# A change to a kernel

A Trainium2 kernel in raw Bass. Each change is traced through the code before it is run; then its result is given, and at the end why.

## The inputs

From the reference program:

~~~python
D_MODEL = 1024
BATCH = 1
SEQ = 256
DEPTH = 1
HEAD_DIM = 64
GRID_W = 64
NA_HEADS = 8
NA_KH = 8
NA_KW = 16
DIL_CONFIGS = ((128, 1), (512, 4), (2048, 16))
DIL_HEADS_PER_GROUP = 4
DIL_HEADS = DIL_HEADS_PER_GROUP * len(DIL_CONFIGS)
DIL_QBLOCK = 64
ROT_DIM = HEAD_DIM // 4
ROPE_THETA = 500000.0
D_FF = -(-8 * D_MODEL // (3 * 256)) * 256
EPS = 1e-6
NEG_INF = -1e30
WA = NA_HEADS * HEAD_DIM
WB = DIL_HEADS * HEAD_DIM
WB_OUT = DIL_HEADS_PER_GROUP * HEAD_DIM
W_IN = 3 * WA + 3 * WB + 2 * D_MODEL
f32 = jnp.float32
DEPTH_2 = 2
D_FF_2 = 2816
CONV_K = 4
SSM_EXPAND = 2
SSM_INNER = SSM_EXPAND * D_MODEL
SSM_HEAD_DIM = 64
SSM_HEADS = SSM_INNER // SSM_HEAD_DIM
SSM_GROUPS = 4
SSM_STATE = 128
SSM_CONV_DIM = SSM_INNER + 2 * SSM_GROUPS * SSM_STATE
SSM_CHUNK = 128
DN_HEADS = 8
DN_HEAD_K = 128
DN_HEAD_V = 128
DN_K_DIM = DN_HEADS * DN_HEAD_K
DN_V_DIM = DN_HEADS * DN_HEAD_V
DN_CONV_DIM = 2 * DN_K_DIM + DN_V_DIM
DN_CHUNK = 64
IN_DIM = sum(IN_SPLIT_SIZES)
def setup_inputs(seed=0):
    out = dict(first_inputs(seed))
    for name, value in second_inputs(seed + 1).items():
        if name != "x":
            out[name + "_2"] = value
    return out
def setup_inputs(seed=0):
    import zlib
    import numpy as np
    out = dict(_drawn_inputs(seed))
    spreads = {}
    factors = {'g_norm1': 8.0,
     'b_gate': 8.0,
     'g_qa': 8.0,
     'g_ka': 8.0,
     'g_qb': 8.0,
     'g_kb': 8.0,
     'rpb': 8.0,
     'ffn1_norm_2': 4.05,
     'ssm_conv_b_2': 3.076,
     'ssm_norm_2': 19.801,
     'dn_norm_2': 30.022,
     'ffn2_norm_2': 5.681,
     'final_norm_2': 8.712,
     'g_norm2': 3.449}
    for name, (base, spread) in spreads.items():
        noise = np.random.default_rng([zlib.crc32(name.encode()), seed]).standard_normal(out[name].shape)
        drawn = base * np.exp(spread * noise) if base else spread * noise
        out[name] = __import__('jax').numpy.asarray(drawn.astype(out[name].dtype))
    for name, factor in factors.items():
        out[name] = (out[name] * factor).astype(out[name].dtype)
    return out
~~~

## The kernel

This version passes the check below. Parts that the changes do not touch are left out, as marked.

~~~python
import concourse.bass as bass
from concourse import mybir
from contextlib import ExitStack
import numpy as np
F32 = mybir.dt.float32
F32R = mybir.dt.float32r
ACT = mybir.ActivationFunctionType
ALU = mybir.AluOpType
AX = mybir.AxisListType
P = 128
S = 256
D = 1024
KT = D // P
HD = 64
# ... lines 15 to 23 left out
NA_HEADS, DIL_SLOTS, DIL_GROUPS = 8, 4, 3
# ... lines 25 to 27 left out
XBC_TILES, QKV_TILES, ZS_TILES, ZD_TILES = 24, 24, 16, 8
CONV_TILES = XBC_TILES + QKV_TILES
# ... lines 30 to 35 left out
PANEL = 2048
RING = 3
PARTS = 2
ROUND = 6
ADA_FIRST, ADA_PANELS = 8, 24
# ... lines 41 to 43 left out
FFN_PANELS = 3 * HID_PAIRS
# ... lines 45 to 47 left out
Q_LAYERS = Q_FFN0 + FFN_PANELS
L_CONV = CONV_TILES // 2
L_ZS, L_ZD, L_GATES = ZS_TILES // 2, ZD_TILES // 2, KT
L_WIDE = L_CONV + L_ZS + L_ZD + L_GATES
L_PROJ, L_WOUT = 12, 4
LQ_FFN1 = 0
LQ_WIDE = LQ_FFN1 + FFN_PANELS
LQ_PROJ = LQ_WIDE + L_WIDE
# ... lines 56 to 64 left out
    at, out = 0, {}
# ... lines 66 to 74 left out
LEVELS = 5
UNITS_DN = 4 * LEVELS
TURNS_DN = 4 + UNITS_DN
# ... lines 78 to 83 left out
PLAIN = range(20, 26)
# ... lines 85 to 89 left out
CONSTS, CONSTS_N = columns([("ident", P), ("cum128", P), ("floor128", P), ("halves", 2), ("ident2", HD), ("pairs", HD),
                            ("levels", LEVELS * HD), ("select", 3 * P)])
ROPES, ROPES_N = columns([("swap", P), ("cos", S), ("sin", S), ("dil", DIL_GROUPS * 2 * S)])
DVE_B1, DVE_LAYER = 256, 512
def build_program(nc, w_stream, ada_stream, x_tok, final_row, pack1, pack2, consts, ropes, na_bias, out_tok):
    with ExitStack() as ctx:
        def sb(name, shape):
            return ctx.enter_context(nc.sbuf_tensor(name, shape, F32))
        def sem(name):
            return ctx.enter_context(nc.semaphore(name))
        ARENA_N = CONV_TILES * S + 10752
        ARENA = sb("ARENA", [P, ARENA_N])
# ... lines 102 to 104 left out
        ring = sb("ring", [P, RING, PANEL])
        H = sb("H", [P, 2, D])
        SQ = sb("SQ", [P, KT * S])
        U = SQ[:, :].rearrange("p (t n) -> p t n", t=KT)
        OUT = SQ[:, :].rearrange("p (t n) -> p t n", t=2)
        def sb_part(name, shape):
            return ctx.enter_context(nc.sbuf_tensor(name, shape, F32R))
        HI, LO = sb_part("HI", [P, PARTS, PANEL]), sb_part("LO", [P, PARTS, PANEL])
        UH, UL = sb_part("UH", [P, KT, S]), sb_part("UL", [P, KT, S])
# ... lines 114 to 117 left out
        CON = sb("CON", [P, CONSTS_N])
# ... lines 119 to 125 left out
        XPAD = sb("XPAD", [P, 2, 2, S + 3])
# ... lines 127 to 139 left out
        BIAS = region(2 * NA_HEADS * S).rearrange("p (m e t n) -> p m e t n", e=2, t=2, n=S)
        ROP = region(ROPES_N)
        SC_AT = taken[0]
        SC = region(2 * 1536).rearrange("p (b n) -> p b n", b=2)
# ... lines 144 to 154 left out
        ADA1 = ARENA[:, 0:ADA_FIRST * PANEL].rearrange("p (b n) -> p b n", b=ADA_FIRST)
# ... lines 156 to 160 left out
        GS = sb("GS", [P, 24])
# ... lines 162 to 205 left out
        bank_pair = [ctx.enter_context(nc.psum_tensor(f"banks{i}", [P, 1024], F32))[:, :].rearrange("p (b n) -> p b n", b=2)
                     for i in range(4)]
        bank = [bank_pair[i // 2][:, i % 2, :] for i in range(8)]
        BLOCKS = [(b, w, j) for j in range(2) for b, w in ((0, 0), (1, 0), (0, 1), (1, 1))]
        def part64(i):
            return slice(HD * i, HD * i + HD)
        def at_block(group, j):
            return slice(P * group + HD * j, P * group + HD * j + HD)
        def inverses(g):
            return TI[:, g, :].rearrange("p (b n) -> p b n", b=2)[:, :, 0:P]
        def inverse_block(b, w, j, g):
            return TI[part64(b ^ w), g, 2 * P * b + HD * j:2 * P * b + HD * j + HD]
        def matrix_block(b, w, j, g):
            return TI[part64(b ^ w), g, 2 * P * b + P + HD * j:2 * P * b + P + HD * j + HD]
        def turned_block(b, w, j, g):
            return TT[part64(b), g, at_block(b ^ w, j)]
# ... lines 222 to 230 stand in the diff
        gu_done, hid_product, hid_turned, hidh_ready = (
# ... lines 232 to 234 left out
        down_done = sem("down_done")
# ... lines 236 to 241 stand in the diff
        out_stored = sem("out_stored")
# ... lines 243 to 245 left out
        rms_ready, nrstd_ready, diag_ready, turned_done, u_ready = (
            sem("rms_ready"), sem("nrstd_ready"), sem("diag_ready"), sem("turned_done"), sem("u_ready"))
        wide_free = sem("wide_free")
# ... lines 249 to 283 left out
        first_ready, turn_done, turn_ready = sem("first_ready"), sem("turn_done"), sem("turn_ready")
        inv_u_done, inv_u_ready, inv_v_done, inv_ready = (
# ... lines 286 to 293 left out
        def con(name):
            return CON[:, CONSTS[name][0]:CONSTS[name][1]]
# ... lines 296 to 301 left out
        def tiles(x, t):
            return x.rearrange("p (t n) -> p t n", t=t)
# ... lines 304 to 309 left out
        FILL_B1_NORM1, FILL_B1_MERGE, FILL_B1_NORM2, FILL_LAYER = 0, 1, 2, 3
        FIRST_BANKS, TURN_BANKS, TURN_BANKS_WOUT = (3, 0, 1, 2), (6, 0, 1, 2), (2, 3, 0, 1)
        DOWNS_B1, DOWNS_LAYER = 2 + 3, 3 + 2 + 3
        block = ctx.enter_context(nc.Block())
        @block.sync
# ... lines 315 to 327 stand in the diff
                    load(r * RING + s, s)
            sp.dma_start(FINAL, final_row).then_inc(final_loaded, 16)
            for j in range(4):
                b, t = j // 2, j % 2
                cols = slice(b * 512, b * 512 + 512)
                sp.wait_ge(out_ready, j + 1)
                sp.dma_start(out_tok[:, t, cols], OUT[:, t, cols]).then_inc(out_stored, 16)
            sp.wait_ge(out_stored, 64)
# ... lines 336 to 349 stand in the diff
                pool.wait_ge(hi_ready, 2 * (q + 1 + panels))
                nc.gpsimd.tensor_tensor(LO[:, q % PARTS, :], ring[:, q % RING, :], HI[:, q % PARTS, :].bitcast(F32),
                                        ALU.subtract).then_inc(lo_ready, 2)
            def split_half(q, h, panels):
                pool.wait_ge(lo_ready, 2 * (q + panels) + h)
                pool.wait_ge(hi_ready, 2 * (q + panels) + h + 1)
                at = slice(h * PANEL // 2, (h + 1) * PANEL // 2)
                nc.gpsimd.tensor_tensor(LO[:, q % PARTS, at], ring[:, q % RING, at], HI[:, q % PARTS, at].bitcast(F32),
                                        ALU.subtract).then_inc(lo_ready, 1)
            split(Q_FFN0 + 1)
            for l in range(LAYERS):
                pool.wait_ge(ul_ready, KT * (FILL_LAYER + 4 * l))
# ... lines 362 to 376 left out
                for g in range(GROUPS):
                    pool.wait_ge(xdt_ready, 8 * l + g + 1)
                    nc.gpsimd.tensor_tensor(tiles(XEND[:, g * 512:(g + 1) * 512], 8),
                                            tiles(XDT[:, 0, g * 512:(g + 1) * 512], 8),
                                            spread(END_A[:, 8 * g:8 * g + 8], HD), ALU.mult).then_inc(xend_ready, 1)
                for i in range(ROW_BUFFERS, 16):
                    pool.wait_ge(seg_ready, 16 * l + i - ROW_BUFFERS + 1)
                    if i - ROW_BUFFERS >= 8:
                        pool.wait_ge(row_exp_ready, 8 * l + i - ROW_BUFFERS - 7)
# ... lines 386 to 396 stand in the diff
                at = slice(h * PANEL // 2, (h + 1) * PANEL // 2)
                return tiles(HI[:, q % PARTS, at], 2), tiles(LO[:, q % PARTS, at], 2)
# ... lines 399 to 403 left out
            def both(parts, f):
                return f(parts[0]), f(parts[1])
            def u_parts(k):
                return UH[:, k, :], UL[:, k, :]
            def turn_rows(n, p, to):
# ... lines 409 to 414 left out
                mm.then_inc(turned_done, 1)
            def scaled_turns(d, banks):
                pe.wait_ge(diag_ready, d + 1)
                for p in range(KT // 2):
                    for e in range(2):
                        for t in range(2):
                            k = 2 * p + e
                            mm = nc.tensor.matmul(bank[banks[p]][:, e * S + t * P:e * S + (t + 1) * P],
                                                  H[:, t, k * P:(k + 1) * P], DIAG[:, t, :], start=True, stop=True)
                    mm.then_inc(turned_done, 1)
            def rows_product(out, left, right, at, start, stop):
                (lh, ll), (rh, rl) = left, right
# ... lines 427 to 433 stand in the diff
                    both_k = [(k, e) for k in (2 * pair, 2 * pair + 1) for e in range(2)]
                    def part(left, k, e, right, start, stop):
# ... lines 436 to 441 stand in the diff
                        part(low, k, e, UH, start=False, stop=False)
                    pe.wait_ge(ul_ready, KT * fill + 2 * pair + 2)
                    for k, e in both_k:
                        mm = part(high, k, e, UL, start=False, stop=(k == KT - 1))
                return mm
            def wide(w, q, rounds, par, fill=None):
                if fill is not None:
                    src = both(panel(q, rounds), lambda x: tiles(x, KT))
                    pe.wait_ge(wide_free, w + 1)
                    both_tiles((bank[4 + par],), src, fill).then_inc(panel_used, 2)
# ... lines 452 to 459 stand in the diff
                    mm = product(bank[4 + par][:, e * S:(e + 1) * S], both(src, lambda x: x[:, k, e * P:(e + 1) * P]),
                                 u_parts(k), start=(k == 0), stop=(k == KT - 1))
                if e == 1:
                    mm.then_inc(panel_used, 2)
            def plain_half(w, q, rounds, par, e):
                if e == 0:
                    pe.wait_ge(panel_loaded[q % RING], 16 * (q // RING + 1) + 16 * (ROUND // RING) * rounds)
                    pe.wait_ge(wide_free, w + 1)
                src = tiles(ring[:, q % RING, :], KT)
# ... lines 469 to 471 left out
                mm.then_inc(*((panel_used, 2) if e == 0 else (lo_ready, 2)))
# ... lines 473 to 477 left out
                return nc.tensor.matmul(out, column.to_broadcast([P, P]), con("ident"), start=True, stop=True)
            def ffn(f, q0, rounds, fill, turns=None):
# ... lines 480 to 518 left out
                def down(i, q, rr, par, first=False, turning=None):
                    pe.wait_ge(hidden_ready, done + i + 1)
                    for e in range(2):
# ... lines 522 to 529 left out
                        mm.then_inc(panel_used, 1)
                        if e == 0 and turning is not None:
                            turn_hidden(*turning)
                def last_down(i, q, rr, par):
                    pe.wait_ge(hidden_ready, done + i + 1)
                    halves = [half_panel(q, e, rr) for e in range(2)]
                    for b in range(2):
                        for t in range(2):
# ... lines 538 to 541 left out
                            mm.then_inc(*((down_done, 1) if 2 * b + t < 3 else (panel_used, 2)))
# ... lines 543 to 550 left out
                gate_up(10, q0 + 29, rounds, 4)
                down(9, q0 + 31, rounds, 1, turning=(10, 0))
# ... lines 553 to 559 stand in the diff
                    src = tiles(ADA2[:, n % 2, :], KT)
                if n == ADA_FIRST:
                    pe.wait_ge(ada_taken, 1)
                for k in range(KT):
                    group = slice(k % 4 * 32, k % 4 * 32 + 32)
                    mm = nc.tensor.matmul(bank[6][group, 0:S], CPAD[:, k, 31 - n:63 - n], src[:, k, :],
# ... lines 566 to 568 left out
            def ada_columns(batch):
                pe.wait_ge(ada_taken, batch + 1)
                for e in range(2):
                    mm = nc.tensor.matmul(bank[7 - batch][:, 256 + 32 * e:288 + 32 * e], ADA_SUM[:, e * P:(e + 1) * P],
                                          FOLD, start=True, stop=True)
# ... lines 574 to 584 stand in the diff
                pe.wait_ge(hsq_ready, pr + 1)
# ... lines 586 to 591 left out
                                          SQ[:, sq:sq + S], start=(s == 0), stop=(s == (1 if first else 2)))
# ... lines 593 to 598 stand in the diff
                    pe.wait_ge(scored, NA_UNITS)
# ... lines 600 to 616 left out
            def b1_half(q, e):
# ... lines 618 to 620 left out
                src = both(panel(q), lambda x: tiles(x, KT))
# ... lines 622 to 631 left out
            def turn(u):
                if u < NA_UNITS:
                    pe.wait_ge(scaled_ready, u + 1)
                    src, at = SC[:, u % 2, :], (0, S)
                else:
                    d, g = (u - NA_UNITS) // DIL_GROUPS, (u - NA_UNITS) % DIL_GROUPS
                    pe.wait_ge(scaled_ready, NA_UNITS + d + 1)
                    src, at = SC[:, d % 2, :], (g * S, (DIL_GROUPS + g) * S)
# ... lines 640 to 682 left out
            def gate_rows(i, at):
# ... lines 684 to 686 left out
                    pe.wait_ge(gate_rows_ready, 2)
# ... lines 688 to 694 stand in the diff
                head_sums(q - 1)
                ada_rows(ADA_FIRST + q)
# ... lines 697 to 699 left out
            ada_rows(ADA_FIRST + 5)
# ... lines 701 to 758 left out
            for i in range(2):
                src = both(panel(Q_PROJ1 + i), lambda x: tiles(x, 4))
# ... lines 761 to 767 left out
            src = both(panel(Q_PROJ1 + 2), lambda x: tiles(x, 2))
# ... lines 769 to 794 left out
            with pe.Fori(0, LAYERS) as l:
                rounds = l * L_ROUNDS
                fill = FILL_LAYER + 4 * l
                w0 = WIDE0 + L_WIDE * l
# ... lines 799 to 846 left out
                    mm = nc.tensor.transpose(bank[7][:, g * P:(g + 1) * P], CONV[:, B_TILE + g, 0:P], con("ident"))
# ... lines 848 to 898 left out
                        mm = nc.tensor.matmul(bank[banks[g]][:, 0:S], con("ident")[own, 32 * g + c:32 * g + c + 1].to_broadcast([32, P]),
                                              rows[own, :], start=True, stop=True)
# ... lines 901 to 911 left out
                def qk_spread(c):
                    pe.wait_ge(qkr_ready, 2 * l + c // 2 + 1)
                    if c:
                        pe.wait_ge(qk_ready, 4 * l + c)
# ... lines 916 to 924 stand in the diff
                        group_sum((j - 3) // 2)
# ... lines 926 to 969 left out
                def first_turn(g):
# ... lines 971 to 977 left out
                    else:
                        pe.wait_ge(turn_ready, TURNS_DN * l + g - 1)
# ... lines 980 to 984 left out
                    for b, w, j in BLOCKS:
                        e = 2 * w + j
                        mm = nc.tensor.matmul(to[part64(b ^ w), b, P + HD * j:P + HD * j + HD], con("ident")[part64(b), part64(b)],
                                              MT[part64(b), g, e * P + HD * b:e * P + HD * b + HD], start=True, stop=True)
                    for w in range(2):
                        for j in range(2):
                            e = 2 * w + j
# ... lines 992 to 1031 stand in the diff
                                              con("ident")[part64(b ^ w), part64(b ^ w)], start=True, stop=True)
                    mm.then_inc(turn_done, 1)
                def last_u(g):
                    if g == 0:
                        pe.wait_ge(inv_ready, UNITS_DN * (l + 1) - 3)
                        pe.wait_ge(inv_u_ready, UNITS_DN * (l + 1))
                    elif g == 1:
                        pe.wait_ge(inv_ready, UNITS_DN * (l + 1))
# ... lines 1040 to 1047 left out
                def last_v(g):
                    pe.wait_ge(last_u_ready, 4 * l + g + 1)
                    if g < 2:
                        pe.wait_ge(turn_ready, TURNS_DN * (l + 1))
# ... lines 1052 to 1115 left out
                for g in range(4):
# ... lines 1117 to 1128 stand in the diff
                last_u(1)
# ... lines 1130 to 1166 left out
                for c in range(4):
# ... lines 1168 to 1173 left out
                    for half in range(2):
                        src = both(panel(Q_LAYERS + LQ_PROJ + 3 * c + half, rounds), lambda x: tiles(x, KT))
# ... lines 1176 to 1185 left out
                    src = both(panel(Q_LAYERS + LQ_PROJ + 3 * c + 2, rounds), lambda x: tiles(x, KT))
# ... lines 1187 to 1195 left out
        def _(act):
# ... lines 1197 to 1200 left out
            def split_half(q, h, rounds=0):
                act.wait_ge(panel_loaded[q % RING], 16 * (q // RING + 1) + 16 * (ROUND // RING) * rounds)
                if q >= PARTS:
                    act.wait_ge(panel_used, 2 * (q - PARTS + ROUND * rounds) + h + 1)
                at = slice(h * PANEL // 2, (h + 1) * PANEL // 2)
                nc.scalar.activation(HI[:, q % PARTS, at], ring[:, q % RING, at], ACT.Copy).then_inc(hi_ready, 1)
            def split(q, rounds=0):
                split_half(q, 0, rounds)
                split_half(q, 1, rounds)
            def fill_high(counter, before):
                for k in range(KT // 2):
                    act.wait_ge(counter, before(k))
                    nc.scalar.activation(UH[:, 2 * k:2 * k + 2, :], U[:, 2 * k:2 * k + 2, :],
                                         ACT.Copy).then_inc(uh_ready, 2)
# ... lines 1215 to 1295 left out
            load_root()
# ... lines 1297 to 1305 stand in the diff
                                     scale=1.0 / HD).then_inc(hrms_ready, 1)
            def panel_out(q):
                split(q + PARTS)
                kind, i = B1_ORDER[q]
                act.wait_ge(panel_used, 2 * (q + 1))
                if kind == "value":
                    nc.scalar.activation(VT[:, :, i * S:(i + 1) * S], tiles(bank[4 + q % 2][:, :], 2),
                                         ACT.Copy).then_inc(wide_free, 1)
# ... lines 1314 to 1317 left out
                nc.scalar.activation(PROJ[:, at:at + 2, :], tiles(bank[4 + q % 2][:, :], 2), ACT.Copy).then_inc(wide_free, 1)
                if kind == "head":
                    act.wait_ge(wide_free, q + 3)
# ... lines 1321 to 1404 left out
            with act.Fori(0, LAYERS) as l:
                used0 = Q_LAYERS + L_PANELS * l
                rounds = L_ROUNDS * l
                fill = FILL_LAYER + 4 * l
                def ahead(q):
                    split(Q_LAYERS + q + PARTS, rounds)
# ... lines 1411 to 1493 left out
                                         CONV[:, 4 * g:4 * g + 4, :], ACT.Square).then_inc(ysq_ready, 1)
# ... lines 1495 to 1504 stand in the diff
                        act.wait_ge(yg_ready, 8 * l + j - 1)
                    nc.scalar.activation(tiles(ZT[:, j % 2, :], 2), tiles(bank[4 + j % 2][:, :], 2),
                                         ACT.Silu).then_inc(wide_free, 1)
                    if j < SCAN_CONV // 2:
                        for i in range(2):
                            conv_silu(L_CONV - SCAN_CONV + 2 * j + i)
# ... lines 1511 to 1522 left out
                def late_gate(j):
                    q = LQ_WIDE + L_CONV + L_ZS + j
                    ahead(q)
                    act.wait_ge(panel_used, 2 * (used0 + q + 1))
# ... lines 1527 to 1542 left out
                def first_turned(g):
                    act.wait_ge(turn_done, TURNS_DN * l + g + 1)
                    pair = bank_pair[1 if g % 2 == 0 else 3]
# ... lines 1546 to 1655 left out
        def _(dve):
# ... lines 1657 to 1677 left out
            def split_half(q, h, rounds=0):
                dve.wait_ge(hi_ready, 2 * (q + ROUND * rounds) + h + 1)
                at = slice(h * PANEL // 2, (h + 1) * PANEL // 2)
                nc.vector.tensor_tensor(LO[:, q % PARTS, at], ring[:, q % RING, at], HI[:, q % PARTS, at].bitcast(F32),
                                        ALU.subtract).then_inc(lo_ready, 1)
            def split(q, rounds=0):
                dve.wait_ge(hi_ready, 2 * (q + 1 + ROUND * rounds))
                nc.vector.tensor_tensor(LO[:, q % PARTS, :], ring[:, q % RING, :], HI[:, q % PARTS, :].bitcast(F32),
                                        ALU.subtract).then_inc(lo_ready, 2)
# ... lines 1687 to 1700 left out
                    ins = nc.vector.tensor_scalar(DIAG[:, t, :], con("ident"), NRSTD[:, t:t + 1], None, ALU.mult)
# ... lines 1702 to 1718 left out
            def scaled_fill(n, fill, gain, shift=None, banks=TURN_BANKS):
                for p in range(KT // 2):
                    dve.wait_ge(turned_done, 4 * n + p + 1)
                    for e in range(2):
                        k = 2 * p + e
                        nc.vector.tensor_scalar(U[:, k, :], bank[banks[p]][:, e * S:(e + 1) * S], gain[:, k:k + 1],
                                                None if shift is None else shift[:, k:k + 1], ALU.mult,
                                                *(() if shift is None else (ALU.add,))).then_inc(u_ready, 1)
                    if p:
                        fill_low(fill, p - 1)
                fill_low(fill, KT // 2 - 1)
# ... lines 1730 to 1777 left out
            def residual(j, src, scale):
                b, t = j // 2, j % 2
                cols = slice(b * 512, b * 512 + 512)
                if isinstance(scale, float):
                    nc.vector.scalar_tensor_tensor(H[:, t, cols], src, scale, H[:, t, cols],
                                                   ALU.mult, ALU.add).then_inc(residual_ready, 1)
                    return
                need(step(nc.vector.tensor_tensor(RTMP[:, j % 2, :], src, scale[:, cols], ALU.mult)))
                nc.vector.tensor_tensor(H[:, t, cols], H[:, t, cols], RTMP[:, j % 2, :], ALU.add).then_inc(residual_ready, 1)
# ... lines 1787 to 1789 left out
            def ada_take(batch):
                dve.wait_ge(ada_rows_done, (ADA_FIRST, ADA_PANELS)[batch])
                nc.vector.tensor_copy(ADA_SUM[:, :], bank[6][:, 0:S]).then_inc(ada_taken, 1)
            def ada_copy(batch):
                dve.wait_ge(ada_done, batch + 1)
                n = (slice(0, ADA_FIRST), slice(ADA_FIRST, ADA_PANELS))[batch]
                nc.vector.tensor_tensor(mods[:, :, n], tiles(bank[7 - batch][:, 256:320], 2)[:, :, n], b_ada[:, :, n],
                                        ALU.add).then_inc(ada_copied, 1)
# ... lines 1798 to 1818 stand in the diff
                nc.vector.reciprocal(HROOT[:, :], HROOT[:, :]).then_inc(hrstd_ready, 1)
            gains = [GS[:, 16:17]] * 2 + [pk1("g_ka")] * 2 + [GS[:, 17:18]] * 3 + [pk1("g_kb")] * 3
            def head_norm(pr):
                dve.wait_ge(hspread_done, pr // 2 + 1)
                x = PROJ[:, 2 * pr:2 * pr + 2, :]
                nc.vector.scalar_tensor_tensor(x, x, gains[pr], bank_pair[pr % 2][:, :, 0:S],
                                               ALU.mult, ALU.mult).then_inc(hnorm_ready, 1)
            def rotate(pr):
# ... lines 1827 to 1831 left out
                nc.vector.tensor_tensor(x, x, tiles(SQ[:, pr % 4 * 512:pr % 4 * 512 + 512], 2), ALU.add).then_inc(heads_ready, 1)
# ... lines 1833 to 1840 left out
            def na_score(n):
# ... lines 1842 to 1846 left out
                for e in range(2):
                    add = nc.vector.tensor_tensor(SC[:, n % 2, e * S:(e + 1) * S], bank[e][:, 0:S],
# ... lines 1849 to 1852 left out
            def dil_score(d, g):
# ... lines 1854 to 1857 left out
                for e in range(2):
                    at = (e * DIL_GROUPS + g) * S
                    add = nc.vector.tensor_tensor(SC[:, d % 2, at:at + S], bank[e][:, 0:S],
# ... lines 1861 to 1969 left out
            with dve.Fori(0, LAYERS) as l:
# ... lines 1971 to 1974 left out
                fill = FILL_LAYER + 4 * l
                def ahead(q):
                    split(Q_LAYERS + q + PARTS, rounds)
# ... lines 1978 to 2016 left out
                def convolve(j, b):
                    steps = 16 + 192 * l + 8 * j
                    dve.wait_ge(wide_free, WIDE0 + L_WIDE * l + j + 3)
                    for tap in (3, 2, 1, 0):
                        for e2 in range(2):
                            acc, src = conv_out[:, j, e2 * S:(e2 + 1) * S], XPAD[:, b, e2, tap:tap + S]
# ... lines 2023 to 2029 left out
                def convolve_tile(j, b, e2):
# ... lines 2031 to 2033 left out
                    for n, tap in enumerate((2, 1, 0)):
                        src, wt = XPAD[:, b, e2, tap:tap + S], w3[:, j, 4 * e2 + tap:4 * e2 + tap + 1]
# ... lines 2036 to 2072 left out
                def scan_out(m):
# ... lines 2074 to 2076 left out
                    for e2 in range(4):
                        x_ = CONV[:, 4 * g + e2, tok]
                        ins = nc.vector.scalar_tensor_tensor(x_, x_, pk2("ssm_d", 4 * g + e2),
                                                             bank[2 + m % 2][:, e2 * P:(e2 + 1) * P], ALU.mult, ALU.add)
                    ins.then_inc(y_taken, 1)
                for i in range(16):
                    mix(i)
                    if i % 2 == 0 and i >= 2:
                        scan_out(i // 2 - 1)
# ... lines 2086 to 2095 stand in the diff
                    rms = GRMS[:, GROUP_SLOT[g], :]
                    need(step(nc.vector.reciprocal(rms, rms)))
# ... lines 2098 to 2110 left out
                def qk_norm(c):
                    dve.wait_ge(qkb_done, 4 * l + c + 1)
                    for g in range(4):
# ... lines 2114 to 2124 stand in the diff
                    nc.vector.tensor_tensor(x_, x_, tiles(ZT[:, j % 2, :], 2), ALU.mult).then_inc(yg_ready, 1)
# ... lines 2126 to 2168 left out
                def inverse_masked(n):
                    dve.wait_ge(inv_u_done, UNITS_DN * l + n + 1)
                    if n >= 2:
                        dve.wait_ge(inv_v_done, UNITS_DN * l + n - 1)
                    v = n // 4
                    mask = con("levels")[:, v * HD:(v + 1) * HD]
                    nc.vector.tensor_tensor(UB[:, n % 2, 0:2 * P].rearrange("p (r j n) -> p r j n", r=2, j=2),
                                            bank_pair[0][:, :, 0:P].rearrange("p r (j n) -> p r j n", j=2),
                                            mask.unsqueeze(1).unsqueeze(1).to_broadcast([P, 2, 2, HD]),
                                            ALU.mult).then_inc(inv_u_ready, 1)
                def inverse_update(n):
                    g = n % 4
                    dve.wait_ge(inv_v_done, UNITS_DN * l + n + 1)
                    if n >= 4:
# ... lines 2183 to 2189 stand in the diff
                                            spread(BETA[:, g // 2, 4 * (g % 2):4 * (g % 2) + 4], P), ALU.mult).then_inc(vn_ready, 1)
                def right_side(b):
                    dve.wait_ge(ks_done, 2 * l + b + 1)
                    for e in range(4):
                        at = slice(e * P, (e + 1) * P)
# ... lines 2195 to 2349 left out
    for at in (0, HD):
# ... lines 2351 to 2374 left out
    at = np.where(seen, row_off * (2 * NA_KW - 1) + col_off, flat.shape[1] - 1)
# ... lines 2376 to 2430 left out
~~~

## The check

Each version is built for the chip and then run in the instruction-level simulator with its race detector on. The run must end, and the outputs must be finite and agree with the reference within bounds. A version can fail by a data race, a semaphore race, a deadlock, NaN or inf, wrong values, a read of memory that it has not written, or a refusal by the build. The simulator fills memory that was never written with NaN and refuses most reads of bytes that still belong to an earlier tile.

## Change 1, to the kernel above

~~~diff
--- before.py
+++ after.py
@@ -222,9 +222,8 @@
         panel_loaded = [sem(f"panel_loaded{i}") for i in range(RING)]
         hi_ready, lo_ready = sem("hi_ready"), sem("lo_ready")
         panel_used = sem("panel_used")
-        early_low = sem("early_low")
         uh_ready, ul_ready = sem("uh_ready"), sem("ul_ready")
-        ada1_loaded = [sem(f"ada1_loaded{i}") for i in range(ADA_FIRST // 2)]
+        ada1_loaded = [sem(f"ada1_loaded{i}") for i in range(ADA_FIRST // 2 + 1)]
         ada2_loaded = [sem(f"ada2_loaded{i}") for i in range(2)]
         ada_rows_done, ada_taken, ada_done, ada_copied = (
             sem("ada_rows_done"), sem("ada_taken"), sem("ada_done"), sem("ada_copied"))
@@ -236,6 +235,7 @@
         oth_ready, otl_ready = sem("oth_ready"), sem("otl_ready")
         branch_hi, branch_lo = sem("branch_hi"), sem("branch_lo")
         x_loaded, pack1_loaded, consts_loaded = sem("x_loaded"), sem("pack1_loaded"), sem("consts_loaded")
+        ident_loaded = sem("ident_loaded")
         bias_loaded = sem("bias_loaded")
         ropes_loaded, pack2_loaded = sem("ropes_loaded"), sem("pack2_loaded")
         fills_done = sem("fills_done")
@@ -315,13 +315,15 @@
         def _(sp):
             sp.dma_start(PK1[:, :], pack1).then_inc(pack1_loaded, 16)
             sp.dma_start(H[:, :, :], x_tok).then_inc(x_loaded, 16)
-            sp.dma_start(CON[:, :], consts).then_inc(consts_loaded, 16)
+            sp.dma_start(con("ident"), consts[:, 0:P]).then_inc(ident_loaded, 16)
             for i in range(ADA_FIRST):
-                sp.dma_start(ADA1[:, i, :], ada_stream[i]).then_inc(ada1_loaded[i // 2], 16)
+                sp.dma_start(ADA1[:, i, :], ada_stream[i]).then_inc(ada1_loaded[max(i // 2, i - 3)], 16)
             def load(q, slot):
                 sp.dma_start(ring[:, slot, :], w_stream[q]).then_inc(panel_loaded[slot], 16)
             for q in range(RING):
                 load(q, q)
+                if q == 1:
+                    sp.dma_start(CON[:, P:CONSTS_N], consts[:, P:CONSTS_N]).then_inc(consts_loaded, 16)
             with sp.Fori(1, N_PANELS // RING) as r:
                 for s in range(RING):
                     sp.wait_ge(lo_ready, 2 * ((r - 1) * RING + s + 1))
@@ -336,14 +338,21 @@
         @block.gpsimd
         def _(pool):
             pool.wait_ge(ada_rows_done, ADA_FIRST)
+            pool.wait_ge(hi_ready, 1)
             for b in range(2):
                 pool.dma_start(ADA2[:, b, :], ada_stream[ADA_FIRST + b]).then_inc(ada2_loaded[b], 16)
-            for b in range(2):
-                pool.dma_start(BIAS[:, 2 * b:2 * b + 2, :, :, :], na_bias[b]).then_inc(bias_loaded, 16)
-            pool.dma_start(ROP, ropes).then_inc(ropes_loaded, 16)
+            for k in range(KT // 2):
+                pool.wait_ge(uh_ready, 2 * k + 2)
+                at = slice(2 * k, 2 * k + 2)
+                nc.gpsimd.tensor_tensor(UL[:, at, :], U[:, at, :], UH[:, at, :].bitcast(F32), ALU.subtract).then_inc(ul_ready, 2)
             for n in range(ADA_FIRST + 2, ADA_PANELS):
                 pool.wait_ge(ada_rows_done, n - 1)
                 pool.dma_start(ADA2[:, n % 2, :], ada_stream[n]).then_inc(ada2_loaded[n % 2], 16)
+                if n in (ADA_FIRST + 2, ADA_FIRST + 3):
+                    b = n - ADA_FIRST - 2
+                    pool.dma_start(BIAS[:, 2 * b:2 * b + 2, :, :, :], na_bias[b]).then_inc(bias_loaded, 16)
+                if n == ADA_FIRST + 5:
+                    pool.dma_start(ROP, ropes).then_inc(ropes_loaded, 16)
             pool.wait_ge(consts_loaded, 16)
             def split(q, panels=0):
                 pool.wait_ge(lo_ready, 2 * (q + panels))
@@ -386,11 +395,8 @@
                     load_rows(i)
         @block.tensor
         def _(pe):
-            def panel(q, rounds=0, early=None):
-                if early is None:
-                    pe.wait_ge(lo_ready, 2 * (q + 1 + ROUND * rounds))
-                else:
-                    pe.wait_ge(early_low, early)
+            def panel(q, rounds=0):
+                pe.wait_ge(lo_ready, 2 * (q + 1 + ROUND * rounds))
                 return HI[:, q % PARTS, :], LO[:, q % PARTS, :]
             def half_panel(q, h, rounds=0):
                 pe.wait_ge(lo_ready, 2 * (q + ROUND * rounds) + h + 1)
@@ -427,7 +433,7 @@
                 nc.tensor.matmul(out, lh[:, at], rh, start=start, stop=False)
                 nc.tensor.matmul(out, lh[:, at], rl, start=False, stop=False)
                 return nc.tensor.matmul(out, ll[:, at], rh, start=False, stop=stop)
-            def both_tiles(outs, src, fill):
+            def both_tiles(outs, src, fill, halves=None):
                 one_bank = len(outs) == 1
                 high, low = src
                 for pair in range(KT // 2):
@@ -436,6 +442,8 @@
                         out = outs[0][:, e * S:(e + 1) * S] if one_bank else outs[e]
                         return nc.tensor.matmul(out, left[:, k, e * P:(e + 1) * P], right[:, k, :], start=start, stop=stop,
                                                 skip_group_check=True)
+                    if halves is not None and pair == 2:
+                        pe.wait_ge(lo_ready, halves + 2)
                     pe.wait_ge(uh_ready, KT * fill + 2 * pair + 2)
                     for k, e in both_k:
                         part(high, k, e, UH, start=(k == 0 and not (one_bank and e)), stop=False)
@@ -452,8 +460,8 @@
                     return
                 for e in range(2):
                     wide_half(w, q, rounds, par, e)
-            def wide_half(w, q, rounds, par, e, early=None):
-                src = both(panel(q, rounds, early), lambda x: tiles(x, KT))
+            def wide_half(w, q, rounds, par, e):
+                src = both(panel(q, rounds), lambda x: tiles(x, KT))
                 if e == 0:
                     pe.wait_ge(wide_free, w + 1)
                 for k in range(KT):
@@ -553,7 +561,7 @@
                 last_down(10, q0 + 32, rounds, 0)
             def ada_rows(n):
                 if n < ADA_FIRST:
-                    pe.wait_ge(ada1_loaded[n // 2], 32)
+                    pe.wait_ge(ada1_loaded[max(n // 2, n - 3)], 32 if n < ADA_FIRST - 2 else 16)
                     src = tiles(ADA1[:, n, :], KT)
                 else:
                     pe.wait_ge(ada2_loaded[n % 2], 16 * ((n - ADA_FIRST) // 2 + 1))
@@ -574,11 +582,13 @@
                 mm.then_inc(ada_done, 1)
             pe.wait_ge(fills_done, 1)
             pe.wait_ge(c_ready, 1)
-            pe.wait_ge(consts_loaded, 16)
+            pe.wait_ge(ident_loaded, 16)
             scaled_turns(0, FIRST_BANKS)
             for n in range(ADA_FIRST):
                 ada_rows(n)
             ada_columns(0)
+            for _ in range(5):
+                nc.tensor.matmul(bank[5][:, 0:S], con("ident"), H[:, 0, 0:S], start=True, stop=True)
             def head_sums(pr):
                 if pr == 0:
                     pe.wait_ge(halves_ready, 1)
@@ -593,6 +603,7 @@
                 mm.then_inc(hss_ready, 1)
             def head_spread(c):
                 if c == 0:
+                    pe.wait_ge(consts_loaded, 16)
                     pe.wait_ge(hrstd_ready, 1)
                 elif c == 2:
                     pe.wait_ge(hrstd_ready, 2)
@@ -688,7 +699,9 @@
                 for j in range(KT):
                     mm = spread_tokens(bank[6 + j // 4][:, j % 4 * P:(j % 4 + 1) * P], MOD[:, at + j:at + j + 1])
                 mm.then_inc(gate_rows_done, 1)
-            wide(0, 0, 0, 0, FILL_B1_NORM1)
+            pe.wait_ge(lo_ready, 1)
+            pe.wait_ge(wide_free, 1)
+            both_tiles((bank[4],), (tiles(HI[:, 0, :], KT), tiles(LO[:, 0, :], KT)), FILL_B1_NORM1, 0).then_inc(panel_used, 2)
             ada_rows(ADA_FIRST)
             for q in range(1, 5):
                 b1_panel(q)
@@ -916,9 +929,7 @@
                     spread_rows(c, QROOT[:, c // 2, :], Q_BANKS).then_inc(qkb_done, 1)
                 for j in range(L_ZS):
                     if L_CONV + j not in PLAIN:
-                        for e in range(2):
-                            wide_half(w0 + L_CONV + j, Q_LAYERS + LQ_WIDE + L_CONV + j, rounds, j % 2, e,
-                                      l + 1 if L_CONV + j == PLAIN[-1] + 1 else None)
+                        wide(w0 + L_CONV + j, Q_LAYERS + LQ_WIDE + L_CONV + j, rounds, j % 2)
                     if 4 <= j:
                         qk_spread(j - 4)
                     if j % 2 == 1 and j >= 3:
@@ -992,40 +1003,42 @@
                             mm = nc.tensor.matmul(to[part64(w), 0, 2 * P + HD * j:2 * P + HD * j + HD], con("ident")[part64(0), part64(0)],
                                                   MT[part64(0), g, e * P + HD:e * P + P], start=True, stop=True)
                     mm.then_inc(turn_done, 1)
-                def inverse_u(n):
+                def inverse_u(n, r=0):
                     g = n % 4
                     if n < 4:
                         pe.wait_ge(turn_ready, TURNS_DN * l + g + 1)
                     else:
-                        pe.wait_ge(inv_ready, UNITS_DN * l + n - 3)
+                        pe.wait_ge(inv_ready, UNITS_DN * l + 4 * r + n - 3)
                     if n == 0:
                         pe.wait_ge(v_taken, 4 * l + 3)
                         pe.wait_ge(k_taken, 2 * l + 1)
                     else:
-                        pe.wait_ge(inv_u_ready, UNITS_DN * l + n)
+                        pe.wait_ge(inv_u_ready, UNITS_DN * l + 4 * r + n)
                     pe.nop(nofuse=True)
                     for b, w, j in BLOCKS:
                         mm = nc.tensor.matmul(bank_pair[0][part64(b), b ^ w, HD * j:HD * j + HD], matrix_block(b, w, j, g),
                                               inverse_block(b, w, j, g), start=True, stop=True)
                     mm.then_inc(inv_u_done, 1)
-                def inverse_v(n):
+                def inverse_v(n, r=0):
                     g = n % 4
-                    pe.wait_ge(inv_u_ready, UNITS_DN * l + n + 1)
-                    if n >= 4:
-                        pe.wait_ge(turn_ready, TURNS_DN * l + n + 1)
+                    pe.wait_ge(inv_u_ready, UNITS_DN * l + 4 * r + n + 1)
+                    if n >= 2:
+                        pe.wait_ge(turn_ready, TURNS_DN * l + 4 * r + n + 1)
                     if n == 0:
+                        pe.wait_ge(wide_free, 2 + w0 + L_CONV + L_ZS + 4)
+                    elif n == 1:
                         pe.wait_ge(turn_ready, TURNS_DN * l + 3)
                     else:
-                        pe.wait_ge(inv_ready, UNITS_DN * l + n)
+                        pe.wait_ge(inv_ready, UNITS_DN * l + 4 * r + n - 1)
                     pe.nop(nofuse=True)
                     for b, w, j in BLOCKS:
-                        mm = nc.tensor.matmul(bank_pair[1][part64(b ^ w), b, HD * j:HD * j + HD], turned_block(b, w, j, g),
+                        mm = nc.tensor.matmul(bank_pair[2 - n % 2][part64(b ^ w), b, HD * j:HD * j + HD], turned_block(b, w, j, g),
                                               UB[part64(b), n % 2, at_block(b ^ w, j)], start=True, stop=True)
                     mm.then_inc(inv_v_done, 1)
-                def inverse_turn(n):
+                def inverse_turn(n, r=0):
                     g = n % 4
-                    pe.wait_ge(inv_ready, UNITS_DN * l + n + 1)
-                    pe.wait_ge(turn_ready, TURNS_DN * l + n + 4)
+                    pe.wait_ge(inv_ready, UNITS_DN * l + 4 * r + n + 1)
+                    pe.wait_ge(turn_ready, TURNS_DN * l + 4 * r + n + 4)
                     pe.nop(nofuse=True)
                     for b, w, j in BLOCKS:
                         mm = nc.tensor.matmul(bank_pair[3][part64(b), b ^ w, HD * j:HD * j + HD], inverse_block(b, w, j, g),
@@ -1117,12 +1130,20 @@
                     first_turn(g)
                 inverse_u(0)
                 inverse_u(1)
-                for n in range(UNITS_DN):
+                inverse_v(0)
+                inverse_u(2)
+                inverse_v(1)
+                inverse_u(3)
+                inverse_turn(0)
+                with pe.Fori(0, LEVELS - 1) as r:
+                    for n in range(2, 6):
+                        inverse_v(n, r)
+                        inverse_u(n + 2, r)
+                        inverse_turn(n - 1, r)
+                for n in range(UNITS_DN - 2, UNITS_DN):
                     inverse_v(n)
-                    if n + 2 < UNITS_DN:
-                        inverse_u(n + 2)
-                    if n:
-                        inverse_turn(n - 1)
+                    inverse_turn(n - 1)
+                pe.wait_ge(inv_ready, UNITS_DN * (l + 1) - 1)
                 late_wide(L_ZD, 0)
                 inverse_turn(UNITS_DN - 1)
                 last_u(0)
@@ -1297,9 +1318,17 @@
             for j in range(4):
                 square(0, j)
             root(0)
-            split(0)
-            split(1)
-            fill_high(u_ready, lambda k: 2 * k + 2)
+            def first_high(k):
+                act.wait_ge(u_ready, 2 * k + 2)
+                nc.scalar.activation(UH[:, 2 * k:2 * k + 2, :], U[:, 2 * k:2 * k + 2, :], ACT.Copy).then_inc(uh_ready, 2)
+            split_half(0, 0)
+            first_high(0)
+            split_half(0, 1)
+            first_high(1)
+            first_high(2)
+            split_half(1, 0)
+            first_high(3)
+            split_half(1, 1)
             def head_root(i):
                 act.wait_ge(hss_ready, (NA_PAIRS, HEAD_PAIRS)[i])
                 nc.scalar.activation(HROOT[:, :], bank[7 * i][:, 0:S], ACT.Sqrt, bias=EPST[:, :],
@@ -1495,10 +1524,9 @@
                 def qk_root(i):
                     act.wait_ge(qkss_done, 2 * l + i + 1)
                     nc.scalar.activation(QROOT[:, i, :], bank[6 + i][:, 0:S], ACT.Sqrt, bias=EPST[:, :]).then_inc(qkrms_ready, 1)
-                ahead(LQ_WIDE + L_CONV)
                 act.wait_ge(y_taken, 8 * l + 8)
                 for j in range(L_ZS):
-                    if 1 <= j < L_ZS - 1:
+                    if j < L_ZS - 1:
                         ahead(LQ_WIDE + L_CONV + j)
                     act.wait_ge(lo_ready if L_CONV + j in PLAIN else panel_used, 2 * (used0 + LQ_WIDE + L_CONV + j + 1))
                     if j >= 2:
@@ -1798,21 +1826,29 @@
                 dve.wait_ge(ada_copied, batch + 1)
             sum_squares(0)
             reciprocal_rms(0)
-            dve.wait_ge(consts_loaded, 16)
+            dve.wait_ge(ident_loaded, 16)
             diagonals(0)
             ident4 = tiles(con("ident"), 4)
             need(step(nc.vector.tensor_tensor(FOLD, ident4[:, 0, :], ident4[:, 1, :], ALU.add)))
             need(step(nc.vector.tensor_tensor(FOLD, FOLD, ident4[:, 2, :], ALU.add)))
             need(step(nc.vector.tensor_tensor(FOLD, FOLD, ident4[:, 3, :], ALU.add)))
             ada_take(0)
-            split(0)
             shift1, scale1, gate1, shift2, scale2, gate2 = [MOD[:, 8 * i:8 * i + 8] for i in range(6)]
             ada_copy(0)
             step(nc.vector.scalar_tensor_tensor(GS[:, 0:8], scale1, 1.0, pk1("g1", 0, 8), ALU.add, ALU.mult))
             step(nc.vector.tensor_scalar(GS[:, 16:17], pk1("g_qa"), HD ** -0.5, None, ALU.mult))
             need(step(nc.vector.tensor_scalar(GS[:, 17:18], pk1("g_qb"), HD ** -0.5, None, ALU.mult)))
-            scaled_fill(0, FILL_B1_NORM1, GS[:, 0:8], shift1, FIRST_BANKS)
-            split(1)
+            for p in range(KT // 2):
+                dve.wait_ge(turned_done, p + 1)
+                for k in (2 * p, 2 * p + 1):
+                    at = k % 2 * S
+                    nc.vector.tensor_scalar(U[:, k, :], bank[FIRST_BANKS[p]][:, at:at + S], GS[:, k:k + 1], shift1[:, k:k + 1],
+                                            ALU.mult, ALU.add).then_inc(u_ready, 1)
+                if p in (0, 2):
+                    split_half(0, p // 2)
+            split_half(1, 0)
+            split_half(1, 1)
+            dve.wait_ge(consts_loaded, 16)
             nc.vector.tensor_copy(HALVES[:, 30:32], con("halves")).then_inc(halves_ready, 1)
             def head_reciprocal(i):
                 dve.wait_ge(hrms_ready, i + 1)
@@ -2086,10 +2122,6 @@
                     for p, at in enumerate((-2,) + SCAN_SLOTS):
                         if 4 <= i - at <= 5:
                             convolve_tile(L_CONV - SCAN_CONV + p, p % 2, i - at - 4)
-                q26 = Q_LAYERS + LQ_WIDE + PLAIN[-1] + 1
-                dve.wait_ge(hi_ready, 2 * (q26 + 1 + ROUND * rounds))
-                nc.vector.tensor_tensor(LO[:, q26 % PARTS, :], ring[:, q26 % RING, :], HI[:, q26 % PARTS, :].bitcast(F32),
-                                        ALU.subtract).then_inc(early_low, 1)
                 scan_out(7)
                 def group_norm(g):
                     dve.wait_ge(yrms_ready, 4 * l + g + 1)
@@ -2114,11 +2146,9 @@
                         x_ = QKV[:, 4 * c + g, :]
                         ins = nc.vector.tensor_tensor(x_, x_, bank[Q_BANKS[g]][:, 0:S], ALU.mult)
                     ins.then_inc(qk_ready, 1)
-                dve.wait_ge(early_low, l + 1)
-                dve.wait_ge(lo_ready, 2 * (q26 + ROUND * rounds))
-                dve.sem_inc(lo_ready, 2)
+                dve.wait_ge(lo_ready, 2 * (Q_LAYERS + LQ_WIDE + PLAIN[-1] + 1 + ROUND * rounds))
                 for j in range(L_ZS):
-                    if 1 <= j < L_ZS - 1:
+                    if j < L_ZS - 1:
                         ahead(LQ_WIDE + L_CONV + j)
                     dve.wait_ge(wide_free, 2 + WIDE0 + L_WIDE * l + L_CONV + j + 1)
                     x_ = CONV[:, 2 * j:2 * j + 2, :]
@@ -2183,7 +2213,7 @@
                         dve.wait_ge(inv_ready, UNITS_DN * l + n - 3)
                     if n >= UNITS_DN - 4:
                         nc.vector.memset(tiles(TT[part64(1), g, :], 4)[:, :, part64(0)], 0.0)
-                    nc.vector.tensor_tensor(inverses(g), inverses(g), bank_pair[1][:, :, 0:P], ALU.subtract).then_inc(inv_ready, 1)
+                    nc.vector.tensor_tensor(inverses(g), inverses(g), bank_pair[2 - n % 2][:, :, 0:P], ALU.subtract).then_inc(inv_ready, 1)
                 def new_values(g):
                     dve.wait_ge(vn_done, 4 * l + g + 1)
                     nc.vector.tensor_tensor(tiles(VN[:, g, :], 4), tiles(bank[g][:, :], 4),
~~~

### Trace

1. The diff, in order.
 - Semaphores: `early_low` goes, `ident_loaded` comes, and `ada1_loaded` grows from 4 to 5.
 - SP: CON is loaded as `con("ident")` and `CON[:, P:CONSTS_N]`; the ADA1 semaphore index becomes `max(i // 2, i - 3)`.
 - Pool: it waits for `hi_ready` 1, writes UL for fill 0, and issues BIAS and ROP later.
 - PE: the `early` argument goes; `both_tiles` gains `halves`; five extra matmuls go to bank 5; `consts_loaded` is waited for in `head_spread(0)`; the first panel starts on its first half.
 - PE inverse: `inverse_v` alternates bank pairs 2 and 1; the 20 units become a head, a loop over r and a tail.
 - ACT and DVE: first split and fill interleaved by halves; the early split of panel 26 removed; `inverse_update` reads `bank_pair[2 - n % 2]`.

2. ADA1 semaphores. i = 0..7 gives indices 0,0,1,1,2,2,3,4, so five semaphores. Waits are 32 for n < 6 and 16 for n = 6, 7. Semaphores 0 to 2 receive 32 each, 3 and 4 receive 16 each. Every wait needs the full total of its semaphore, so no partial DMA count can satisfy it.

3. Is any non-ident constant read before the second CON load lands? `ident` is the first entry of `columns`, so it is 0:P. DVE waits for `ident_loaded` before `diagonals(0)` and FOLD, and PE before `scaled_turns`. `HALVES` is copied after `dve.wait_ge(consts_loaded, 16)`, and `head_sums(0)` waits for `halves_ready`. `head_spread(0)` now waits itself, and Pool keeps its wait. The printed reads are covered.

4. First fill, by hand. ACT: half (0,0) gives hi 1; `first_high(0)` needs u 2; half (0,1) gives hi 2; highs 1 and 2 need u 4 and 6; half (1,0) gives hi 3; high 3 needs u 8; half (1,1) gives hi 4.
 DVE: U0, U1 (u 2), `split_half(0, 0)` needs hi 1; U2..U5 (u 6), `split_half(0, 1)` needs hi 2, which needs only u 2; U6, U7 (u 8); then hi 3 and hi 4. Each need is met by earlier work, so there is no cycle.

5. Pool UL for fill 0. Pool waits `uh_ready` 2k+2. ACT's increment follows its read of U, which followed `u_ready`, so U and UH are both written. Increments of 2 reach 8, matching PE's `ul_ready` 2*pair+2. Output F32R with a bitcast UH is the same form as Pool's LO split; all operands are SBUF, which GpSimd may use.
 U lies in SQ: can a later SQ writer overtake Pool's read? `panel_out(0)` waits `panel_used` 2, which PE raises after waiting `ul_ready` 8. Head squares come after that, so the read is finished.

6. First panel on PE. k is 256 columns of PANEL 2048, so half 0 holds k 0..3, pairs 0 and 1. `lo_ready` 1 precedes them, and pair 2 waits `halves + 2` = 2. DVE alone raises these values. Bank 4 keeps its `wide_free` 1 wait and the panel still raises `panel_used` by 2.

7. Pool's DMA order. n = 10 needs `ada_rows_done` 9, after panel 0 on PE; panel 0 needs UL, written earlier in Pool's order. BIAS goes out after n = 10 and 11, ROP after n = 13, which needs 12 rows, meaning `ada_rows(11)` at q = 3. PE's panels 1 to 4 show no wait on either. Norm and rotation follow `head_spread`, after `hrstd_ready`. The destination of these loads was already free at `ada_rows_done` 8, still waited for. The exact places where DVE waits for them are left out.

8. The five matmuls into bank 5 read `ident` and H. H is loaded, since `diag_ready` follows the sum of squares of it. Could they collide with another engine? The printed work before them uses banks 3, 0, 1, 2, 6 and 7. The next bank 5 write is PE's panel 1, and the Trainium skill's tensor-engine page says matmuls complete in program order. They are complete start/stop groups, so nothing accumulates onto them.

9. Panel 26. PLAIN is 20..25. The ACT loop at j = 0 now calls `ahead(LQ_WIDE + L_CONV)`, which splits 26; DVE at j = 0 does the same. DVE first waits `lo_ready` 2*26 (plus offset), so PE's plain increments for 24 and 25 come before DVE's. ACT waits `y_taken` first, raised by `scan_out(7)`, which DVE no longer delays behind `hi_ready`. PE reaches panel 26 at j = 2 and waits the normal `lo_ready`. j = 0..6 splits 26..32, the same set as before.

10. Inverse loop numbering. Head: u0 u1 v0 u2 v1 u3 t0. r = 0: v2 u4 t1 to v5 u7 t4. r = 1 begins v6 u8 t5. r = 3: v14 u16 t13 to v17 u19 t16. Tail: v18 t17 v19 t18, then t19. Every unit occurs once, and waits add 4r. g and parity depend on n mod 4 and n mod 2, unchanged by 4r.

11. Is a bank pair overwritten before DVE reads it? v(n) waits `inv_ready` n-1, meaning update n-2, the last user of the same pair. v2 needs 1 (update 0), v3 needs 2, v14 needs 13 and v19 needs 18. v1 takes pair 1 after `turn_ready` 3, when first turns 0 and 2 have left it. The DVE update uses the identical `2 - n % 2`.
 TT: v(n) waits `turn_ready` n+1; turn n-4 yields 4+(n-4)+1 = n+1. v0 needs TT 0, covered by `turn_ready` 1 in `inverse_u(0)`; v1 needs 2 and waits for 3.

12. Pair 2 is banks 4 and 5, the wide banks. v0 waits `wide_free` 2+w0+24+8+4. DVE's drain wait for panel j is 2+WIDE0+L_WIDE*l+L_CONV+j+1, so this means all four ZD panels are drained. `late_wide(L_ZD, 0)` is the next wide panel, so these four appear issued earlier. Its own `wide_free` is already met; does it overwrite v18? `pe.wait_ge(inv_ready, UNITS_DN * (l + 1) - 1)` is 19, update 18, the last even unit. v19 is on pair 1.
 Whether ACT drains the fourth ZD panel before it must serve turns lies in omitted lines; that leaves some deadlock risk.

13. Turns: t(n) waits `turn_ready` n+4, so pair 3 is empty, and `inv_ready` n+1. Update n+4 follows v(n+4), which waits `turn_ready` n+5, so it cannot overwrite TI during t(n).

14. Weighing: no fault is established. The riskiest new access is v0, v2, ..., v18 in banks 4 and 5; the `wide_free` wait closes its start, and the `inv_ready` wait before `late_wide` its end. The forecast is a pass, with the unseen ACT order as the chief doubt.

Verdict before the run: it passes the check (chance of passing: 85 in 100).

### Result

The version passed the check. It also gave the right result on a Trainium2 chip.

## Why change 1 passed

A near version failed with a semaphore race:

~~~text
SemaphoreRace: PE (I-323) waits for semaphore $111 ada1_loaded3 >= 32, which can be met by SP (I-69) (incremented it to 32) and also by SP (I-70) (incremented it to 48): on hardware the wait may pass after either.
~~~

From that version to this one:

~~~diff
--- before.py
+++ after.py
@@ -318,5 +318,5 @@
             sp.dma_start(con("ident"), consts[:, 0:P]).then_inc(ident_loaded, 16)
             for i in range(ADA_FIRST):
-                sp.dma_start(ADA1[:, i, :], ada_stream[i]).then_inc(ada1_loaded[min(i // 2, i - 3)], 16)
+                sp.dma_start(ADA1[:, i, :], ada_stream[i]).then_inc(ada1_loaded[max(i // 2, i - 3)], 16)
             def load(q, slot):
                 sp.dma_start(ring[:, slot, :], w_stream[q]).then_inc(panel_loaded[slot], 16)
@@ -562,5 +562,5 @@
             def ada_rows(n):
                 if n < ADA_FIRST:
-                    pe.wait_ge(ada1_loaded[min(n // 2, n - 3)], 32 if n < ADA_FIRST - 2 else 16)
+                    pe.wait_ge(ada1_loaded[max(n // 2, n - 3)], 32 if n < ADA_FIRST - 2 else 16)
                     src = tiles(ADA1[:, n, :], KT)
                 else:
~~~

The rule, taken from the code and the message, is that a wait on a DMA semaphore is sound here when the value awaited is the total that semaphore ever receives. `max(i // 2, i - 3)` gives 0, 0, 1, 1, 2, 2, 3, 4. Semaphores 0 to 2 therefore end at 32 and semaphores 3 and 4 at 16. The waits of `32 if n < ADA_FIRST - 2 else 16` ask for exactly those totals, on the five semaphores now declared.

With `min` the indices are -3, -2, -1, 0, 1, 2, 3, 3. In a list of five, -2 is semaphore 3, so panels 1, 6 and 7 share it and it reaches 48. Only n = 1 waits for 32 there. The message's increments to 32 and to 48 are then likely panels 6 and 7, and PE's wait the one for panel 1.

The Trainium skill's DMA page gives the hardware reason: up to 16 engines finish independently, so another in-flight DMA's increments can fill the count. By the code, the near version also waits for 32 on semaphores that get only 16, such as semaphore 4 for n = 2. That hang was not run.

The other moved work holds by its waits: `inverse_v` by `4 * r + n - 1`, and the late wide panel by `UNITS_DN * (l + 1) - 1`.

The trace in hindsight. The forecast was right. Step 2 decided the place the near version breaks: it listed indices 0,0,1,1,2,2,3,4 and matched every wait to the full total. Steps 10 to 13 closed the inverse loop and the alternating bank pairs with counts that recompute. The doubt in steps 12 and 14, that the ACT order in left-out lines might deadlock on the `wide_free` wait, is settled by the simulator run and by the right result on the chip. Step 7 rested partly on left-out lines for where DVE waits for BIAS and ROP, and step 8 on left-out lines of `b1_half`.

To carry over. When DMAs are regrouped over an array of semaphores by an index formula, write out the index for every DMA, negative Python indices included, and check that each wait equals the total its semaphore receives, or that every increment beyond it is ordered after the wait or after the increments that the wait counts.
